# Two conditioned layers of latent attention, state-space scan, pooling and MLP

A Trainium2 kernel in raw Bass, and a series of changes to it. Each change is traced through the code, then its result is given.

The kernel runs two layers on 512 main and 256 context tokens; each projects its input, mixes it by attention, a bidirectional state-space scan and pooling, and ends in an MLP. In `mixer`, PE, ACT and DVE walk the same numbered slots: slot `t` computes the scores of attention unit `t`, finishes unit `t - 1`, and does one slice of the scan, its normalisation or the pooling. Scores go to `g[0]`; transposed probabilities, value products and the next head's q or k go to `g[1]`; the slices use `m01`, `pd` and `pmod`. Semaphores, many of them per layer, order the engines, counted per unit, chunk or group, and `link` makes DVE wait for its own completed instruction. After the slots ACT's `mix_hi` and DVE's `mix_lo` split the mixed blocks of `proj` into high and low parts for the output matmuls.

## The inputs

The reference program's inputs, by name, type and shape:

~~~text
x: float32 [1, 512, 1024]
c: float32 [1, 1024]
ctx: float32 [1, 256, 1024]
c_ctx: float32 [1024]
mod_w: float32 [2, 1024, 6144]
mod_b: float32 [2, 6144]
norm1_w: float32 [2, 1024]
norm2_w: float32 [2, 1024]
w_in: float32 [2, 1024, 2092]
conv_w: float32 [2, 4, 896]
conv_b: float32 [2, 896]
dt_bias: float32 [2, 2, 6]
a_log: float32 [2, 2, 6]
ssd_d: float32 [2, 6]
ssd_norm_w: float32 [2, 384]
q_a_norm_w: float32 [2, 256]
w_q_b: float32 [2, 256, 576]
kv_a_norm_w: float32 [2, 256]
w_kv_b: float32 [2, 256, 768]
pool_w: float32 [2, 4, 64, 64]
pool_scale: float32 [2, 256]
w_out: float32 [2, 1024, 1024]
w_mlp1: float32 [2, 1024, 4096]
w_mlp2: float32 [2, 4096, 1024]
final_norm_w: float32 [1024]
~~~

## The kernel

This version passes the check below. Parts that the changes do not touch are left out, as marked.

~~~python
from contextlib import ExitStack
import concourse.bass as bass
from concourse import mybir
F32 = mybir.dt.float32
F32R = mybir.dt.float32r
BF16 = mybir.dt.bfloat16
ALU = mybir.AluOpType
ACT = mybir.ActivationFunctionType
AX = mybir.AxisListType
P = 128
D_MODEL, SEQ, CTX_LEN, DEPTH = 1024, 512, 256, 2
T = SEQ + CTX_LEN
KB = D_MODEL // P
EPS = 1e-6
HEADS, HD, GROUPS, STATE = 6, 64, 2, 128
INNER = HEADS * HD
GH = HEADS // GROUPS
GW = GH * HD
QK_NOPE, QK_ROPE, V_HEAD = 64, 32, 64
QK_DIM = QK_NOPE + QK_ROPE
LORA = 256
D_FF = 4 * D_MODEL
NCH = T // P
XCH = SEQ // P
GAP = 8
XO = GAP
CO = GAP + SEQ + GAP
ROW = CO + CTX_LEN + GAP
SPAN = CO + CTX_LEN - XO
B_MISC, B_KVA, B_XS, B_B, B_C, B_QA, B_Z, B_POOL = 0, 1, 3, 6, 8, 10, 12, 15
NBLK = 17
CTX_BLOCKS = B_C
B_ATT = B_KVA
IN_PANELS, OUT_PANELS, FF_GROUPS = NBLK, KB, 4
LAYER_PANELS = IN_PANELS + OUT_PANELS + FF_GROUPS * 2 * KB
MOD_PANELS = 6 * KB
SH1, SC1, G1, SH2, SC2, G2 = range(6)
MOD_EARLY = KB
MOD_START = KB
MOD_IN = IN_PANELS + 1
MOD_OUT = 2 * (OUT_PANELS - 1)
MOD_PER_GROUP = MOD_PANELS // FF_GROUPS
FIRST_IN = MOD_START
FIRST_OUT = FIRST_IN + MOD_IN
FIRST_MLP = FIRST_OUT + MOD_OUT
PV = {}
# ... lines 47 to 51 left out
NPV = _at
CV = {}
# ... lines 54 to 58 left out
NCV = _at
def part_columns(part):
    return ((0, SEQ), (XO, XO + SEQ)) if part == 0 else ((SEQ, T), (CO, CO + CTX_LEN))
def chunk_at(c):
    return XO + P * c if c < XCH else CO + P * (c - XCH)
def build(nc, panels, mod_early, mod_late, x_in, cond_in, cond_rows, params, final_w, consts, masks, wqb_in, wkvb_in, poolw_in, out):
    ctx = ExitStack()
    with ctx:
# ... lines 67 to 125 left out
        DTN = NCH * 2 * HEADS
# ... lines 127 to 129 left out
        g = [ctx.enter_context(nc.psum_tensor(f"g{i}", [P, 1024], F32)) for i in range(2)]
        m01 = ctx.enter_context(nc.psum_tensor("m01", [P, 1024], F32))
        pair = ctx.enter_context(nc.psum_tensor("pair", [P, 1024], F32))
        pd, pmod = pair[:, 0:512], pair[:, 512:1024]
        def sem(name):
            return ctx.enter_context(nc.semaphore(name))
# ... lines 136 to 151 left out
        def before(L, name):
            return L * added[name]
# ... lines 154 to 161 left out
        S = [{**both_layers, **{n: sem(f"{n}_{L}") for n in names}} for L in range(DEPTH)]
        block = ctx.enter_context(nc.Block())
        def c_(name, rows=slice(0, P)):
            return cst[rows, CV[name][0]:CV[name][1]]
        def p_(L, name, i=0, n=1):
            return par[:, L, PV[name][0] + i:PV[name][0] + i + n]
        ident, ones = c_("ident"), c_("ones")
        parts = (0, 1)
        def out_parts(L):
            return (0, 1) if L < DEPTH - 1 else (0,)
        def out_tokens(L):
            return T if L < DEPTH - 1 else SEQ
        def block_parts(L, blk):
            return (0, 1) if L < DEPTH - 1 or blk < CTX_BLOCKS else (0,)
        def span(L, blk):
            return SPAN if len(block_parts(L, blk)) > 1 else SEQ
        def ctx_seen(L, blk):
            return 1 + L * IN_PANELS + min(blk + 1, IN_PANELS if L < DEPTH - 1 else CTX_BLOCKS)
        RUN_OUT, RUN_MLP = [1, 2 + FF_GROUPS], [2, 3 + FF_GROUPS]
        NORM_RUN = [0, RUN_OUT[0], RUN_MLP[0] + FF_GROUPS - 1, RUN_OUT[1], RUN_MLP[1] + FF_GROUPS - 1]
        NORMS = 2 * DEPTH + 1
        first_panel = [L * LAYER_PANELS for L in range(DEPTH)]
        LAST_PANEL = DEPTH * LAYER_PANELS - 1
        CODES = ((B_KVA, "kva_norm"), (B_QA, "qa_norm"))
        MIX = (B_Z, B_Z + 1, B_Z + 2, B_ATT, B_ATT + 1, B_ATT + 2, B_POOL, B_POOL + 1)
        MIX_ORDER = (0, 1, 2, 6, 7, 3, 4, 5)
        def hb(c):
            return proj[:, B_XS:B_XS + 3, :].rearrange("p b w -> p (b w)")[:, c * INNER:(c + 1) * INNER]
        def swapped_rows(n):
            return (rstd if n else wide[:, 0])[QK_NOPE:QK_DIM, 0:SEQ]
        def at_bank(c):
            return g[c % 2][:, 512 * (c // 2 % 2):512 * (c // 2 % 2) + INNER]
        def value_bank(c):
            return g[0][:, 512 * (c % 2):512 * (c % 2) + INNER]
        BACK = (5, 4, 3, 2, 1)
        FORW = (4, 5, 0, 1, 2, 3)
        def wanted(L):
            return [c for c in FORW if c < XCH or L < DEPTH - 1]
        def units(L):
            return [(h, c) for h in range(HEADS) for c in range(out_tokens(L) // P)]
        def slices(L):
            out = [("back", j, c) for j, c in enumerate(BACK)]
            seen = 0
            for j, c in enumerate(FORW):
                if c in wanted(L):
                    out += [("tiles0", j, c, seen), ("tiles1", j, c, seen), ("sum", j, c, seen), ("gate", j, c, seen)]
                    seen += 1
                else:
                    out.append(("state", j, c))
            out += [("norm0",), ("norm1",), ("norm2",), ("pool0",), ("pool1",)]
            return out
        def slots(L):
            return range(max(len(units(L)) + 1, len(slices(L))))
        def kchunks(c):
            return range(NCH) if c < XCH else range(XCH, NCH)
        def prepares(L, t):
            us = units(L)
            if t < len(us) and us[t][0] + 1 < HEADS and us[t][1] < 2:
                return us[t][0] + 1, us[t][1]
            return None, None
        DTI = {n: i for i, ns in enumerate((("v",), ("mag",), ("e",), ("den",), ("s",), ("s2", "csn"), ("poly", "w"), ("dt",),
                                            ("adt",), ("ecs",))) for n in ns}
        def dv(name):
            return dts[:, DTI[name], :]
        def by_chunk(name):
            return dv(name).rearrange("p (c d h) -> p c d h", c=NCH, d=2)
        def by_dir(name):
            return dv(name).rearrange("p (d c h) -> p d c h", d=2, c=NCH)
        @block.sync
        def _(sp):
            def raw_dma(n, i=0, stride=0):
                sp.wait_ge(lo_ready, n - 1 + stride * i)
                sp.dma_start(w_raw[:, n % 2], panels[bass.ds(n + stride * i, 1)].rearrange("a p k n -> p (a k) n"))\
                  .then_inc(raw_loaded[n % 2], 16)
# ... lines 236 to 240 left out
            def cond_dma():
                sp.dma_start(cond_b[:], cond_rows).then_inc(cond_loaded, 16)
            def early_dma(b):
                a, z = b * MOD_EARLY // 2, (b + 1) * MOD_EARLY // 2
                sp.dma_start(mod_raw[:, a:z], mod_early[a:z].rearrange("a p k n -> p a k n")).then_inc(early_loaded[b], 16)
# ... lines 246 to 274 left out
            sp.wait_ge(S[0]["pool_sum"], 2)
            sp.wait_ge(S[0]["gated"], len(wanted(0)))
            cond_dma()
            for j in range(OUT_PANELS):
# ... lines 279 to 298 left out
        def _(pool):
            chain = [0]
            def link(ins):
                chain[0] += 1
                ins.then_inc(pool_chain, 1)
                pool.wait_ge(pool_chain, chain[0])
# ... lines 305 to 339 left out
                def scale(k):
                    if k >= 2:
                        pool.wait_ge(ctx_lo, KB * v + k - 1)
                    nc.gpsimd.tensor_tensor(tmp[:, k % 2, a:z], xres[:, k, a:z], rstd[:, a:z], ALU.mult).then_inc(ctx_scaled, 1)
# ... lines 344 to 350 left out
            def query_weights(L):
                pool.wait_ge(panel_used, 1 + first_panel[L] + IN_PANELS)
                pool.dma_start(wqb[:], wqb_in[L]).then_inc(S[L]["q_loaded"], 16)
# ... lines 354 to 360 left out
            def ropes(L):
                s = S[L]
                R = slice(QK_NOPE, QK_DIM)
# ... lines 364 to 384 left out
        def _(act):
            A = nc.scalar.activation
            chain = [0]
            def link(ins):
                chain[0] += 1
                ins.then_inc(act_chain, 1)
                act.wait_ge(act_chain, chain[0])
            def hi_part(n, i=0, stride=0):
# ... lines 393 to 395 left out
                A(w_hi[:, n % 2], w_raw[:, n % 2], ACT.Copy).then_inc(hi_ready, 1)
            def square(run, m, W, n=None, i=0, stride=0):
                if n is not None:
                    act.wait_ge(psum_free, 1 + n + 1 + stride * i)
# ... lines 400 to 420 left out
            def evacuate_in(n, blk, i=0, stride=0):
                act.wait_ge(panel_used, 1 + n + 1 + stride * i)
                A(proj[:, bass.ds(blk + stride * i, 1), XO:XO + SEQ] if stride else proj[:, blk, XO:XO + SEQ],
                  g[n % 2][:, 0:SEQ], ACT.Copy).then_inc(psum_free, 1)
# ... lines 425 to 451 left out
            def code_rstd(L, j):
# ... lines 453 to 456 left out
                W = T if len(block_parts(L, CODES[j][0])) > 1 else SEQ
# ... lines 458 to 460 left out
            def copy_tok(L, c):
                act.wait_ge(S[L]["tok_tp"], before(L, "tok_tp") + c + 1)
                A(tok[:, c, :], m01[:, 0:5 * P], ACT.Copy).then_inc(S[L]["tok_ready"], 1)
# ... lines 464 to 486 left out
            def mixer(L):
# ... lines 488 to 495 left out
                def copy_swapped(n, src):
                    if n > 1:
                        act.wait_ge(s["rope_done"], n - 1)
                    A(swapped_rows(n), src, ACT.Copy).then_inc(s["swapped"], 1)
                def copy_value(c):
                    act.wait_ge(s["v_ready"], before(L, "v_ready") + c + 1)
                    A(vtok[:, c, :], value_bank(c), ACT.Copy).then_inc(s["v_done"], 1)
                nq = n_out // P
                def prepare(h, stage):
                    if stage == 0:
                        act.wait_ge(s["q_ready"], h + 1)
                        if h >= 2:
                            act.wait_ge(s["s_ready"], nq * (h - 1))
                        A(qT[0:QK_DIM, h % 2, 0:n_out], g[1][0:QK_DIM, 0:n_out], ACT.Copy).then_inc(s["q_copied"], 1)
                        copy_swapped(h + 1, g[1][QK_DIM:P, 0:SEQ])
                    else:
                        act.wait_ge(s["k_ready"], h + 1)
                        A(kT[0:QK_NOPE, h % 2, 0:T], g[1][0:QK_NOPE, 0:T], ACT.Copy).then_inc(s["k_copied"], 1)
# ... lines 514 to 535 left out
                sl = slices(L)
                def tiles(c, seen, gr):
                    for d in range(2):
                        t = 4 * seen + 2 * gr + d
                        act.wait_ge(s["r_ready"], t + 1)
                        if t >= 2:
                            act.wait_ge(s["m_ready"], t - 1)
                        if t >= 4 and t % 4 == 0:
                            act.wait_ge(s["ytok_ready"], seen)
                        for hh in range(GH):
                            h = GH * gr + hh
# ... lines 547 to 556 left out
                def square(slot, b):
                    to = XO + span(L, B_Z + b)
                    return A(wide[:, slot, XO:to], proj[:, B_Z + b, XO:to], ACT.Square)
                def slice_work(kind, *x):
                    if kind == "tiles0":
                        tiles(x[1], x[2], 0)
                    elif kind == "tiles1":
                        tiles(x[1], x[2], 1)
                    elif kind == "norm0":
                        act.wait_ge(s["gated"], len(wanted(L)))
                        square(0, 0)
                        square(1, 1).then_inc(s["gsq_ready"], 1)
                    elif kind == "norm1":
                        act.wait_ge(s["gsum_ready"], 1)
                        act.wait_ge(s["rope_done"], HEADS)
                        square(0, 2).then_inc(s["gsq_ready"], 1)
                        group_rstd([(m01[:, 0:n_out], 0, n_out)], 0)
                    elif kind == "norm2":
                        act.wait_ge(s["gsum_ready"], 2)
                        group_rstd([(pd[:, 0:SEQ], 0, SEQ), (pmod[:, 0:CTX_LEN], SEQ, T)][0:len(out_parts(L))], 1)
                        group_rstd([(m01[:, 0:n_out], 0, n_out)], 2)
                    elif kind in ("pool0", "pool1"):
                        b = int(kind[4:])
                        act.wait_ge(s["pool_mm"], b + 1)
                        for part in out_parts(L):
                            (a, z), (pa, pz) = part_columns(part)
                            ins = A(proj[:, B_POOL + b, pa:pz], m01[:, a:z], ACT.Copy, scale=p_(L, "pool_scale", b))
                        ins.then_inc(s["pool_done"], 1)
                for t in slots(L):
                    if 1 <= t <= len(us):
                        act.wait_ge(s["pt_ready"], t)
                        if t >= 2:
                            act.wait_ge(s["pv_ready"], t - 1)
                        A(PT[:, XCH:NCH, :], g[1][:, SEQ:T], ACT.Copy).then_inc(s["pt_act"], 1)
                    if t < len(us):
                        lo = 0 if us[t][1] < XCH else SEQ
                        act.wait_ge(s["max_ready"], t + 1)
                        if t >= 2:
                            act.wait_ge(s["pt_ready"], t - 1)
                        A(Pm[:, t % 2, lo:T], g[0][:, lo:T], ACT.Exp, bias=sm[:, t % 2, 0:1], scale=float(QK_DIM) ** -0.5,
                          accum_out=sm[:, t % 2, 1:2]).then_inc(s["p_ready"], 1)
                    for work in sl[t:t + 1]:
                        slice_work(*work)
                    h, stage = prepares(L, t)
                    if h is not None:
                        prepare(h, stage)
                def mix_hi(k):
                    for part in out_parts(L):
                        (a, z), (pa, pz) = part_columns(part)
                        ins = A(act_hi[:, k, a:z], proj[:, MIX[k], pa:pz], ACT.Copy)
                    ins.then_inc(s["mix_hi"], 1)
                if L == 0:
                    act.wait_ge(cond_loaded, 48)
                    A(cond_b[:], cond_b[:], ACT.Silu).then_inc(cond_ready, 1)
                act.wait_ge(s["pv_ready"], len(us))
                act.wait_ge(s["ssd_done"], 3)
                act.wait_ge(s["pool_done"], 2)
                mix_hi(MIX_ORDER[0])
                for c in range(0, nq, 2):
                    act.wait_ge(s["at_ready"], c + 1)
                    A(proj[:, B_ATT:B_ATT + 3, chunk_at(c):chunk_at(c) + P], at_bank(c).rearrange("p (b t) -> p b t", b=3),
                      ACT.Copy).then_inc(s["at_act"], 1)
                for k in MIX_ORDER[1:5]:
                    mix_hi(k)
                act.wait_ge(s["at_act"], (nq + 1) // 2)
                act.wait_ge(s["at_dve"], nq // 2)
                for k in MIX_ORDER[5:]:
                    mix_hi(k)
            def mlp(L):
# ... lines 626 to 629 left out
                def group(i, ex, last):
# ... lines 631 to 637 left out
                    for j in range(KB):
                        if j:
                            square(run, j - 1, n_out, out + j - 1, i, S2)
                        if not (last and j >= KB - 2):
                            hi_part(out + j + 2, i, S2)
                    square(run, KB - 1, n_out, out + KB - 1, i, S2)
# ... lines 644 to 683 left out
        def _(dve):
            TT, TS, STT = nc.vector.tensor_tensor, nc.vector.tensor_scalar, nc.vector.scalar_tensor_tensor
            chain = [0]
            def link(ins):
                chain[0] += 1
                ins.then_inc(dve_chain, 1)
                dve.wait_ge(dve_chain, chain[0])
            def lo_part(n, i=0, stride=0):
                dve.wait_ge(hi_ready, n + 1 + stride * i)
                TT(w_lo[:, n % 2], w_raw[:, n % 2], w_hi[:, n % 2].bitcast(F32), ALU.subtract).then_inc(lo_ready, 1)
            def modulation(L, seg0, seg1, used):
                dve.wait_ge(mod_step, used)
# ... lines 696 to 704 left out
            def make_gain(L, which):
                seg = (SC1 if which == 1 else SC2) * KB
                w = p_(L, "norm1" if which == 1 else "norm2", 0, KB).rearrange("p (m c) -> p m c", c=1).broadcast_to([P, KB, 2])
                link(STT(out=gain[:], in0=modv[:, L, seg:seg + KB, :], scalar=1.0, in1=w, op0=ALU.add, op1=ALU.mult))
            def add_square(run, m, W, i=0):
# ... lines 710 to 712 left out
                if m >= 2:
                    dve.wait_ge(sq_added, (KB - 1) * run + m - 1 + (KB - 1) * i)
                TT(rstd[:, 0:W], rstd[:, 0:W], sq[:, m % 2, 0:W], ALU.add).then_inc(sq_added, 1)
            def norm(v, L, which):
                shift = (SH1 if which == 1 else SH2) * KB
# ... lines 718 to 724 left out
                for k in range(KB):
# ... lines 726 to 728 left out
                    STT(out=act_lo[:, k, 0:SEQ], in0=tmp[:, k % 2, 0:SEQ], scalar=modv[:, L, shift + k, 0:1],
                        in1=act_hi[:, k, 0:SEQ].bitcast(F32), op0=ALU.add, op1=ALU.subtract).then_inc(norm_lo, 1)
            def evacuate_in(n, blk, L, i=0, stride=0):
                dve.wait_ge(panel_used, 1 + n + 1 + stride * i)
# ... lines 733 to 775 left out
            def per_head(ap):
                return ap.rearrange("p (h j) -> p h j", j=1).broadcast_to([P, HEADS, HD])
            def by_head(ap):
                return ap.rearrange("p (h j) -> p h j", j=HD)
            def weigh(L, n):
# ... lines 781 to 784 left out
                if n:
                    dve.wait_ge(s["st_ready"], n)
                TT(by_head(xw[:]), by_head(tok[:, c, 0:INNER]), per_head(by_dir("w")[:, d, c, :]), ALU.mult)\
                    .then_inc(s["xw_ready"], 1)
            def code_norm(L, j):
# ... lines 790 to 798 left out
            def mixer(L):
# ... lines 800 to 803 left out
                weigh(L, 0)
                us = units(L)
                sl = slices(L)
                def tiles(c, seen, gr):
                    dve.wait_ge(s["cb_ready"], seen + 1)
                    if seen:
                        dve.wait_ge(s["m_used"], seen)
                    for d in range(2):
                        dve.wait_ge(s["e_ready"], 4 * seen + 2 * gr + d + 1)
                        for hh in range(GH):
                            h = GH * gr + hh
                            ins = STT(out=M[:, gr, d, hh * P:(hh + 1) * P], in0=E[:, d, hh * P:(hh + 1) * P],
                                      scalar=by_chunk("dt")[:, c, d, h:h + 1], in1=pd[:, gr * P:(gr + 1) * P],
                                      op0=ALU.mult, op1=ALU.mult)
                        ins.then_inc(s["m_ready"], 1)
                def forward(j, c):
                    dve.wait_ge(s["st_ready"], len(BACK) + j + 1)
                    if j == 0:
                        link(nc.vector.tensor_copy(hf[:], pd[:, 0:INNER]))
                    else:
                        link(TT(by_head(hf[:]), by_head(hf[:]), per_head(by_chunk("mag")[:, c, 0, :]), ALU.mult))
                        link(TT(hf[:], hf[:], pd[:, 0:INNER], ALU.add))
                    dve.sem_inc(s["hf_ready"], 1)
                    weigh(L, len(BACK) + j + 1)
                def group_norm(b):
                    dve.wait_ge(s["grstd_ready"], b + 1)
                    for part in out_parts(L):
                        (a, z), (pa, pz) = part_columns(part)
                        ins = STT(out=proj[:, B_Z + b, pa:pz], in0=proj[:, B_Z + b, pa:pz], scalar=p_(L, "ssd_norm", b),
                                  in1=rstd[:, a:z], op0=ALU.mult, op1=ALU.mult)
                    ins.then_inc(s["ssd_done"], 1)
                def slice_work(kind, *x):
                    if kind == "back":
                        j, c = x
                        dve.wait_ge(s["st_ready"], j + 1)
                        src = (pd, pmod)[j % 2][:, 0:INNER]
                        if j == 0:
                            link(nc.vector.tensor_copy(hb(c - 1), src))
                        else:
                            link(TT(by_head(hb(c - 1)), by_head(hb(c)), per_head(by_chunk("mag")[:, c, 1, :]), ALU.mult))
                            link(TT(hb(c - 1), hb(c - 1), src, ALU.add))
                        dve.sem_inc(s["hb_ready"], 1)
                        weigh(L, j + 1)
                    elif kind == "state":
                        forward(*x)
                    elif kind == "tiles0":
                        tiles(x[1], x[2], 0)
                    elif kind == "tiles1":
                        tiles(x[1], x[2], 1)
                    elif kind == "sum":
                        j, c, seen = x
                        y = ytok[:]
                        if seen:
                            dve.wait_ge(s["yt_ready"], seen)
                        link(TT(by_head(y), by_head(tok[:, c, 0:INNER]), per_head(p_(L, "ssd_d", 0, HEADS)), ALU.mult))
                        dve.wait_ge(s["yoff_ready"], seen + 1)
                        for d in range(2):
                            if (d == 0 and j > 0) or (d == 1 and c < NCH - 1):
                                link(TT(by_head(E[:, d, :]), by_head(m01[:, 512 * d:512 * d + INNER]),
                                        per_head(by_dir("ecs")[:, d, c, :]), ALU.mult))
                                link(TT(y, y, E[:, d, :], ALU.add))
                    elif kind == "gate":
                        j, c, seen = x
                        if j < NCH - 1:
                            forward(j, c)
                    elif kind == "norm1":
                        group_norm(0)
                    elif kind == "norm2":
                        group_norm(1)
                        group_norm(2)
                def slice_end(kind, *x):
                    if kind in ("tiles0", "tiles1"):
                        seen, gr = x[2], int(kind[5:])
                        dve.wait_ge(s["m_ready"], 4 * seen + 2 * gr + 2)
                        TT(M[:, gr, 0], M[:, gr, 0], M[:, gr, 1], ALU.add).then_inc(s["m_sum"], 1)
                    elif kind == "sum":
                        dve.wait_ge(s["m_used"], x[2] + 1)
                        TT(ytok[:], ytok[:], pmod[:, 0:INNER], ALU.add).then_inc(s["ytok_ready"], 1)
                    elif kind == "gate":
                        j, c, seen = x
                        dve.wait_ge(s["yt_ready"], seen + 1)
                        dve.wait_ge(s["z_done"], before(L, "z_done") + 3)
                        zz = proj[:, B_Z:B_Z + 3, chunk_at(c):chunk_at(c) + P]
                        TT(zz, pmod[:, 0:3 * P].rearrange("p (b t) -> p b t", b=3), zz, ALU.mult).then_inc(s["gated"], 1)
                for t in slots(L):
                    if t < len(us):
                        lo = 0 if us[t][1] < XCH else SEQ
                        dve.wait_ge(s["s_ready"], t + 1)
                        link(nc.vector.tensor_reduce(sm[:, t % 2, 2:3], g[0][:, lo:T], AX.X, ALU.max))
                        TS(sm[:, t % 2, 0:1], sm[:, t % 2, 2:3], -float(QK_DIM) ** -0.5, None, ALU.mult).then_inc(s["max_ready"], 1)
                    if 1 <= t <= len(us):
                        h, c = us[t - 1]
                        dve.wait_ge(s["pt_ready"], t)
                        if t >= 2:
                            dve.wait_ge(s["pv_ready"], t - 1)
                        if c < XCH:
                            nc.vector.tensor_copy(PT[:, 0:XCH, :], g[1][:, 0:SEQ]).then_inc(s["pt_dve"], 1)
                        else:
                            dve.sem_inc(s["pt_dve"], 1)
                        link(nc.vector.reciprocal(sm[:, (t - 1) % 2, 3:4], sm[:, (t - 1) % 2, 1:2]))
                    for work in sl[t:t + 1]:
                        slice_work(*work)
                    if 1 <= t <= len(us):
                        dve.wait_ge(s["pv_ready"], t)
                        TS(ao[:, c, h * V_HEAD:(h + 1) * V_HEAD], g[1][:, T:T + V_HEAD], sm[:, (t - 1) % 2, 3:4], None, ALU.mult)\
                            .then_inc(s["ao_ready"], 1)
                    for work in sl[t:t + 1]:
                        slice_end(*work)
                nq = n_out // P
                for c in range(1, nq, 2):
                    dve.wait_ge(s["at_ready"], c + 1)
                    nc.vector.tensor_copy(proj[:, B_ATT:B_ATT + 3, chunk_at(c):chunk_at(c) + P],
                                          at_bank(c).rearrange("p (b t) -> p b t", b=3)).then_inc(s["at_dve"], 1)
                dve.wait_ge(s["at_ready"], nq)
                for n, k in enumerate(MIX_ORDER):
                    dve.wait_ge(s["mix_hi"], n + 1)
                    for part in out_parts(L):
                        (a, z), (pa, pz) = part_columns(part)
                        ins = TT(act_lo[:, k, a:z], proj[:, MIX[k], pa:pz], act_hi[:, k, a:z].bitcast(F32), ALU.subtract)
                    ins.then_inc(s["mix_lo"], 1)
            def block_product(q, i=0, stride=0):
                if q:
                    dve.wait_ge(mod_step, q + stride * i)
                dve.wait_ge(mod_loaded[q % 2], 16 * (q // 2 + 1) + 8 * stride * i)
                layer = int(q >= FIRST_MLP)
                m = q if q < FIRST_IN else q + KB if q < FIRST_MLP else q - FIRST_MLP
                for v in range(2):
# ... lines 931 to 933 left out
                ins.then_inc(mod_step, 1)
            def add_gated(L, n, gate, m, i=0, stride=0):
                dve.wait_ge(panel_used, 1 + n + 1 + stride * i)
                for part in out_parts(L):
                    (a, z), _ = part_columns(part)
                    ins = STT(out=xres[:, m, a:z], in0=g[n % 2][:, a:z], scalar=modv[:, L, gate * KB + m, part:part + 1],
                              in1=xres[:, m, a:z], op0=ALU.mult, op1=ALU.add)
                ins.then_inc(psum_free, 1)
            def mlp(L):
# ... lines 943 to 946 left out
                def group(i, ex, last):
                    for j in range(KB):
# ... lines 949 to 952 left out
                        STT(out=sq[:, j % 2, 0:n_out], in0=g[(n0 + j) % 2][:, 0:n_out], scalar=0.0, in1=tmp[:, j % 2, 0:n_out],
                            op0=ALU.max, op1=ALU.mult).then_inc(hid_ready, 1)
                        dve.wait_ge(hid_ready, m + 1 + KB * i)
                        dve.sem_inc(psum_free, 1)
# ... lines 957 to 1042 left out
        def _(pe):
            mm = nc.tensor.matmul
            def begin(n, free_ctx, i=0, stride=0):
                pe.wait_ge(lo_ready, n + 1 + stride * i)
                if n > 1 or stride:
                    pe.wait_ge(psum_free, 1 + max(n - 1, 0) + stride * i)
                    if free_ctx is not None:
                        pe.wait_ge(ctx_free, free_ctx + stride * i)
# ... lines 1051 to 1059 left out
            act_split, hid_split = (act_hi, act_lo), (h_hi, h_lo)
            def panel(n, rhs, want_ctx, free_ctx=None, ready=None, i=0, stride=0):
                begin(n, free_ctx, i, stride)
                for k in range(KB):
# ... lines 1064 to 1066 left out
                ins.then_inc(panel_used, 1)
            def two_panels(n, rhs, want_ctx, ready, free_ctx=(None, None), i=0, stride=0, order=range(KB)):
                begin(n, free_ctx[0], i, stride)
                for m, k in enumerate(order):
# ... lines 1071 to 1080 left out
            def early_mod(q):
                for k in range(KB):
                    ins = mm(g[1][:, 2 * q:2 * q + 2], mod_raw[:, q, k, :], cond[:, k, :], start=(k == 0), stop=(k == KB - 1))
                ins.then_inc(mod_used, 1)
            def norm_sums(v):
                W = T if v < 2 * DEPTH - 1 else SEQ
# ... lines 1087 to 1110 left out
            def mixer(L):
# ... lines 1112 to 1118 left out
                                              ident[0:12, 0:12])
                ins.then_inc(s["dt_tp"], 1)
                def value(c):
                    if c >= 2:
                        pe.wait_ge(s["v_done"], c - 1)
                    for k in range(2):
                        ins = mm(value_bank(c), proj[:, B_KVA + k, chunk_at(c):chunk_at(c) + P],
                                 wkvb[:, k, :].rearrange("p (h j) -> p h j", j=P)[:, :, QK_NOPE:P], start=(k == 0), stop=(k == 1))
                    ins.then_inc(s["v_ready"], 1)
                def prepare(h, stage, read=None):
                    if stage == 0:
                        for part in out_parts(L):
                            (a, z), (pa, pz) = part_columns(part)
                            if part and read:
                                pe.wait_ge(s["ao_ready"], read)
                            for k in range(2):
                                ins = mm(g[1][:, a:z], wqb[:, k, h * P:(h + 1) * P], proj[:, B_QA + k, pa:pz],
                                         start=(k == 0), stop=(k == 1))
                        ins.then_inc(s["q_ready"], 1)
                    else:
                        pe.wait_ge(s["swapped"], h + 2)
                        for part in parts:
                            (a, z), (pa, pz) = part_columns(part)
                            if part and read:
                                pe.wait_ge(s["ao_ready"], read)
                            for k in range(2):
                                ins = mm(g[1][0:QK_NOPE, a:z], wkvb[:, k, h * P:h * P + QK_NOPE], proj[:, B_KVA + k, pa:pz],
                                         start=(k == 0), stop=(k == 1))
                        ins.then_inc(s["k_ready"], 1)
                pe.wait_ge(s["code_ready"], 2)
                pe.wait_ge(s["q_loaded"], 16)
                prepare(0, 0)
                pe.wait_ge(s["kv_loaded"], 16)
                for c in range(3, NCH):
                    turn_chunk(L, c)
                    value(c - 3)
                    if c == 3:
                        prepare(0, 1)
                pe.wait_ge(s["adt_ready"], before(L, "adt_ready") + 1)
                adt = by_chunk("adt")
# ... lines 1159 to 1161 left out
                for c in range(3, NCH):
                    value(c)
                def bank_free(h, stage):
                    if stage == 0:
                        pe.wait_ge(s["swapped"], h + 2)
                    else:
                        pe.wait_ge(s["k_copied"], h + 1)
                def state(c, n, dst):
                    pe.wait_ge(s["xw_ready"], n + 1)
                    for gr in range(GROUPS):
                        ins = mm(dst[:, gr * GW:(gr + 1) * GW], tok[:, c, INNER + gr * P:INNER + (gr + 1) * P],
                                 xw[:, gr * GW:(gr + 1) * GW], start=True, stop=True)
                    ins.then_inc(s["st_ready"], 1)
                def tiles(c, seen, gr):
                    for d in range(2):
                        t = 4 * seen + 2 * gr + d
# ... lines 1178 to 1204 left out
                def slice_work(kind, *x):
                    if kind == "back":
                        j, c = x
                        if j >= 2:
                            pe.wait_ge(s["hb_ready"], j - 1)
                        state(c, j, (pd, pmod)[j % 2])
                    elif kind == "state":
                        j, c = x
                        if j:
                            pe.wait_ge(s["hf_ready"], j)
                        else:
                            pe.wait_ge(s["hb_ready"], len(BACK))
                        state(c, len(BACK) + j, pd)
                    elif kind == "tiles0":
                        j, c, seen = x
                        if j:
                            pe.wait_ge(s["hf_ready"], j)
                        pe.wait_ge(s["hb_ready"], len(BACK))
                        cols = slice(chunk_at(c), chunk_at(c) + P)
                        for gr in range(GROUPS):
                            ins = mm(pd[:, gr * P:(gr + 1) * P], proj[:, B_B + gr, cols], proj[:, B_C + gr, cols], start=True, stop=True)
                        ins.then_inc(s["cb_ready"], 1)
                        if seen:
                            pe.wait_ge(s["ytok_ready"], seen)
                        tiles(c, seen, 0)
                    elif kind == "tiles1":
                        tiles(x[1], x[2], 1)
                    elif kind == "sum":
                        j, c, seen = x
                        cols = slice(chunk_at(c), chunk_at(c) + P)
                        pe.wait_ge(s["e_ready"], 4 * seen + 4)
                        for d in range(2):
                            if (d == 0 and j > 0) or (d == 1 and c < NCH - 1):
                                h = hf[:] if d == 0 else hb(c)
                                for gr in range(GROUPS):
                                    ins = mm(m01[:, 512 * d + gr * GW:512 * d + (gr + 1) * GW], proj[:, B_C + gr, cols],
                                             h[:, gr * GW:(gr + 1) * GW], start=True, stop=True)
                        ins.then_inc(s["yoff_ready"], 1)
                        pe.wait_ge(s["m_sum"], 2 * seen + 2)
                        if seen:
                            pe.wait_ge(s["gated"], seen)
                        for h in range(HEADS):
                            ins = mm(pmod[:, h * HD:(h + 1) * HD], M[:, h // GH, 0, (h % GH) * P:(h % GH + 1) * P],
                                     tok[:, c, h * HD:(h + 1) * HD], start=True, stop=True)
                        ins.then_inc(s["m_used"], 1)
                    elif kind == "gate":
                        j, c, seen = x
                        if j < NCH - 1:
                            state(c, len(BACK) + j, pd)
                def slice_end(kind, *x):
                    if kind == "gate":
                        j, c, seen = x
                        pe.wait_ge(s["ytok_ready"], seen + 1)
                        for b in range(3):
                            ins = nc.tensor.transpose(pmod[:, b * P:(b + 1) * P], ytok[:, b * P:(b + 1) * P], ident)
                        ins.then_inc(s["yt_ready"], 1)
                    elif kind == "norm0":
                        pe.wait_ge(s["gsq_ready"], 1)
                        group_sums(0)
                    elif kind == "norm1":
                        pe.wait_ge(s["gsq_ready"], 2)
                        pe.wait_ge(s["grstd_ready"], 1)
                        group_sums(1)
                    elif kind in ("pool0", "pool1"):
                        b = int(kind[4:])
                        pe.wait_ge(s["pool_sum"], b + 1)
                        pe.wait_ge(s["poolw_loaded"], 16)
                        if b:
                            pe.wait_ge(s["pool_done"], 1)
                        else:
                            pe.wait_ge(s["grstd_ready"], 3)
                        for part in out_parts(L):
                            (a, z), (pa, pz) = part_columns(part)
                            ins = mm(m01[:, a:z], poolw[:, b, :], proj[:, B_POOL + b, pa:pz], start=True, stop=True)
                        ins.then_inc(s["pool_mm"], 1)
                pe.wait_ge(s["v_done"], NCH)
                pe.wait_ge(s["kr_rows"], 1)
                bank_free(0, 1)
                us = units(L)
                sl = slices(L)
                nq = n_out // P
                for t in slots(L):
                    if t < len(us):
                        h, c = us[t]
                        if t:
# ... lines 1290 to 1295 left out
                        ins.then_inc(s["s_ready"], 1)
                    if 1 <= t <= len(us):
                        h, c = us[t - 1]
                        pe.wait_ge(s["p_ready"], t)
                        if t >= 2:
                            pe.wait_ge(s["ao_ready"], t - 1)
                        if prepares(L, t - 1)[0] is not None:
                            bank_free(*prepares(L, t - 1))
                        for kc in kchunks(c):
                            ins = nc.tensor.transpose(g[1][:, kc * P:(kc + 1) * P], Pm[:, (t - 1) % 2, kc * P:(kc + 1) * P], ident)
                        ins.then_inc(s["pt_ready"], 1)
                    for work in sl[t:t + 1]:
                        slice_work(*work)
                    if 1 <= t <= len(us):
                        h, c = us[t - 1]
                        pe.wait_ge(s["pt_act"], t)
                        pe.wait_ge(s["pt_dve"], t)
                        for kc in kchunks(c):
                            ins = mm(g[1][:, T:T + V_HEAD], PT[:, kc, :], vtok[:, kc, h * V_HEAD:(h + 1) * V_HEAD],
                                     start=(kc == kchunks(c)[0]), stop=(kc == NCH - 1))
                        ins.then_inc(s["pv_ready"], 1)
                    for work in sl[t:t + 1]:
                        slice_end(*work)
                    if prepares(L, t)[0] is not None:
                        prepare(*prepares(L, t), t)
                pe.wait_ge(s["ao_ready"], len(us))
                for c in range(nq):
                    if c >= 4:
                        pe.wait_ge(s["at_dve" if c % 2 else "at_act"], c // 2 - 1)
                    for b in range(3):
                        ins = nc.tensor.transpose(at_bank(c)[:, b * P:(b + 1) * P], ao[:, c, b * P:(b + 1) * P], ident)
                    ins.then_inc(s["at_ready"], 1)
                pe.wait_ge(s["at_act"], (nq + 1) // 2)
                pe.wait_ge(s["at_dve"], nq // 2)
            def norm_block(v):
                def ready(k):
                    pe.wait_ge(norm_lo, KB * v + k + 1)
                    if v < 2 * DEPTH - 1:
                        pe.wait_ge(ctx_lo, KB * v + k + 1)
                return ready
            def mix_block(L):
                def ready(k):
                    pe.wait_ge(S[L]["mix_lo"], k + 1)
                return ready
# ... lines 1340 to 1345 left out
            for L in range(DEPTH):
# ... lines 1347 to 1350 left out
                def in_ctx(j):
                    return 1 + L * IN_PANELS + max(j - 1, 0)
                with pe.Fori(0, CTX_BLOCKS // 4) as i:
                    two_panels(in0, act_split, True, norm_block(2 * L), (in_ctx(0), in_ctx(1)), i, 4)
# ... lines 1355 to 1369 left out
                    def hidden(k):
                        pe.wait_ge(hid_lo, L * FF_GROUPS * KB + k + 1 + KB * i)
# ... lines 1372 to 1378 left out
def kernel(**inputs):
# ... lines 1380 to 1384 left out
    def blocks(w):
        w = w.reshape(w.shape[:-1] + (w.shape[-1] // P, P))
        return np.moveaxis(w, -1, 0)
    def panel_stack(w):
        n = w.shape[1] // P
        return w.reshape(KB, P, n, P).transpose(2, 1, 0, 3)
# ... lines 1391 to 1417 left out
        def put(name, v):
            params[:, L, PV[name][0]:PV[name][1]] = v
# ... lines 1420 to 1432 left out
    def const(name, v, rows=slice(0, P)):
        consts[rows, CV[name][0]:CV[name][1]] = v
# ... lines 1435 to 1469 left out
    def lora(w):
        return w.reshape(DEPTH, 2, P, w.shape[-1]).transpose(0, 2, 1, 3)
# ... lines 1472 to 1476 left out
    for name in arrays:
        arrays[name] = np.ascontiguousarray(arrays[name])
        args.append(nc.dram_tensor(name, arrays[name].shape, mybir.dt.from_np(arrays[name].dtype), kind="ExternalInput").ap())
    args.append(nc.dram_tensor("out", (P, KB, SEQ), F32, kind="ExternalOutput").ap())
# ... lines 1481 to 1484 left out
~~~

## The check

Each version is built for the chip and then run in the instruction-level simulator with its race detector on. The run must end, and the outputs must be finite and agree with the reference within bounds. A version can fail by a data race (a PSUM bank conflict among them), a semaphore race, a deadlock, NaN or inf, wrong values, a read of memory that it has not written, or a refusal by the build. The simulator fills memory that was never written with NaN and refuses most reads of bytes that still belong to an earlier tile.

## Change 1, to the kernel above

~~~diff
--- before.py
+++ after.py
@@ -816,6 +816,8 @@
                                       scalar=by_chunk("dt")[:, c, d, h:h + 1], in1=pd[:, gr * P:(gr + 1) * P],
                                       op0=ALU.mult, op1=ALU.mult)
                         ins.then_inc(s["m_ready"], 1)
+                    dve.wait_ge(s["m_ready"], 4 * seen + 2 * gr + 2)
+                    TT(M[:, gr, 0], M[:, gr, 0], M[:, gr, 1], ALU.add).then_inc(s["m_sum"], 1)
                 def forward(j, c):
                     dve.wait_ge(s["st_ready"], len(BACK) + j + 1)
                     if j == 0:
@@ -857,11 +859,14 @@
                             dve.wait_ge(s["yt_ready"], seen)
                         link(TT(by_head(y), by_head(tok[:, c, 0:INNER]), per_head(p_(L, "ssd_d", 0, HEADS)), ALU.mult))
                         dve.wait_ge(s["yoff_ready"], seen + 1)
+                        dve.wait_ge(s["m_used"], seen + 1)
                         for d in range(2):
                             if (d == 0 and j > 0) or (d == 1 and c < NCH - 1):
                                 link(TT(by_head(E[:, d, :]), by_head(m01[:, 512 * d:512 * d + INNER]),
                                         per_head(by_dir("ecs")[:, d, c, :]), ALU.mult))
                                 link(TT(y, y, E[:, d, :], ALU.add))
+                        link(TT(y, y, pmod[:, 0:INNER], ALU.add))
+                        dve.sem_inc(s["ytok_ready"], 1)
                     elif kind == "gate":
                         j, c, seen = x
                         if j < NCH - 1:
@@ -872,14 +877,7 @@
                         group_norm(1)
                         group_norm(2)
                 def slice_end(kind, *x):
-                    if kind in ("tiles0", "tiles1"):
-                        seen, gr = x[2], int(kind[5:])
-                        dve.wait_ge(s["m_ready"], 4 * seen + 2 * gr + 2)
-                        TT(M[:, gr, 0], M[:, gr, 0], M[:, gr, 1], ALU.add).then_inc(s["m_sum"], 1)
-                    elif kind == "sum":
-                        dve.wait_ge(s["m_used"], x[2] + 1)
-                        TT(ytok[:], ytok[:], pmod[:, 0:INNER], ALU.add).then_inc(s["ytok_ready"], 1)
-                    elif kind == "gate":
+                    if kind == "gate":
                         j, c, seen = x
                         dve.wait_ge(s["yt_ready"], seen + 1)
                         dve.wait_ge(s["z_done"], before(L, "z_done") + 3)
~~~

The change moves two DVE additions from slice_end into slice_work: the sum of the two directions of M, and the addition of pmod to ytok, which now precedes the ao write of its slot. Two things are to be checked: whether PE can reach the m_used increment without anything DVE issues after its new wait, and whether ytok_ready rises only after the last addition to ytok has completed.

PE's `sum` slice raises `yoff_ready`, then waits for `m_sum` at `2 * seen + 2` and, for `seen` above zero, for `gated` at `seen`; the six `pmod` matmuls follow, the last carrying `m_used`. DVE's new wait stands directly behind `dve.wait_ge(s["yoff_ready"], seen + 1)`, so PE is already past everything earlier in the slot. `tiles` adds one `m_sum` per group, so `2 * seen + 2` are posted by the two slots before, and `gated` reaches `seen` in the previous chunk's `gate` slot. Both precede the new wait in DVE's order, so nothing behind it is needed.

`m_used` at `seen + 1` covers all six matmuls, since the Trainium skill's page "PSUM — Partial Sum Buffer" states that matmuls complete in program order. `link` adds one to `dve_chain` on completion and waits for `chain[0]`. The last addition, `link(TT(y, y, pmod[:, 0:INNER], ALU.add))`, has therefore completed before `dve.sem_inc(s["ytok_ready"], 1)`. PE's `gate` transposes, which read `ytok` and overwrite `pmod`, wait for that count.

Verdict: it passes the check.

Result: the version passed the check.

## Change 2, on top of change 1

~~~diff
--- before.py
+++ after.py
@@ -1123,12 +1123,10 @@
                         ins = mm(value_bank(c), proj[:, B_KVA + k, chunk_at(c):chunk_at(c) + P],
                                  wkvb[:, k, :].rearrange("p (h j) -> p h j", j=P)[:, :, QK_NOPE:P], start=(k == 0), stop=(k == 1))
                     ins.then_inc(s["v_ready"], 1)
-                def prepare(h, stage, read=None):
+                def prepare(h, stage):
                     if stage == 0:
                         for part in out_parts(L):
                             (a, z), (pa, pz) = part_columns(part)
-                            if part and read:
-                                pe.wait_ge(s["ao_ready"], read)
                             for k in range(2):
                                 ins = mm(g[1][:, a:z], wqb[:, k, h * P:(h + 1) * P], proj[:, B_QA + k, pa:pz],
                                          start=(k == 0), stop=(k == 1))
@@ -1137,8 +1135,6 @@
                         pe.wait_ge(s["swapped"], h + 2)
                         for part in parts:
                             (a, z), (pa, pz) = part_columns(part)
-                            if part and read:
-                                pe.wait_ge(s["ao_ready"], read)
                             for k in range(2):
                                 ins = mm(g[1][0:QK_NOPE, a:z], wkvb[:, k, h * P:h * P + QK_NOPE], proj[:, B_KVA + k, pa:pz],
                                          start=(k == 0), stop=(k == 1))
@@ -1315,7 +1311,9 @@
                     for work in sl[t:t + 1]:
                         slice_end(*work)
                     if prepares(L, t)[0] is not None:
-                        prepare(*prepares(L, t), t)
+                        if t:
+                            pe.wait_ge(s["ao_ready"], t)
+                        prepare(*prepares(L, t))
                 pe.wait_ge(s["ao_ready"], len(us))
                 for c in range(nq):
                     if c >= 4:
~~~

The change removes the ao_ready waits inside PE's prepare and puts one wait on ao_ready, for t above zero, in front of the whole call. Two things are to be checked: whether DVE can reach the ao_ready increment for t without anything PE issues from that prepare onward, and whether every earlier read of g[1] has finished before prepare overwrites its columns, at t equal to zero too.

DVE's `ao` write in slot `t` needs `s_ready` at `t + 1`, `pt_ready` at `t`, its slice's counts and `pv_ready` at `t`. PE issues the slot's scores, transposes, slice work and value matmuls before `prepare`; `st_ready`, `cb_ready`, `yoff_ready` and `m_used` rise in that slice work, and `yt_ready` at `seen` in an earlier slot. ACT's copy, Exp and slice work also precede its own `prepare`, the part that waits on `q_ready` or `k_ready`. The increment does not depend on this prepare.

For `t` above zero at most three reads of `g[1]` belong to the unit that the slot finishes: ACT's copy (`pt_act`), DVE's copy (`pt_dve`), made only for `c < XCH`, and DVE's read of `g[1][:, T:T + V_HEAD]` (`ao_ready`). PE waited for the first two at `t` before the value matmuls, and the new line covers the third, in the bank that part 1 writes. ACT's q or k copies of the previous slot's `prepare` were waited for by `bank_free` before the transposes.

At `t` equal to zero neither version waits on `ao_ready`, and in the printed lines the mixer has used `g[1]` for head 0 alone. `prepare(0, 1)` waited for `swapped` at 2, and `bank_free(0, 1)` for `k_copied` at 1 before the loop. Those reads are finished.

Verdict: it passes the check.

Result: the version passed the check.

## Change 3, on top of change 2

~~~diff
--- before.py
+++ after.py
@@ -209,7 +209,8 @@
                 else:
                     out.append(("state", j, c))
             out += [("norm0",), ("norm1",), ("norm2",), ("pool0",), ("pool1",)]
-            return out
+            twos = max(0, len(out) - len(units(L)))
+            return [out[2 * n:2 * n + 2] for n in range(twos)] + [[x] for x in out[2 * twos:]]
         def slots(L):
             return range(max(len(units(L)) + 1, len(slices(L))))
         def kchunks(c):
@@ -595,7 +596,7 @@
                             act.wait_ge(s["pt_ready"], t - 1)
                         A(Pm[:, t % 2, lo:T], g[0][:, lo:T], ACT.Exp, bias=sm[:, t % 2, 0:1], scale=float(QK_DIM) ** -0.5,
                           accum_out=sm[:, t % 2, 1:2]).then_inc(s["p_ready"], 1)
-                    for work in sl[t:t + 1]:
+                    for work in sl[t] if t < len(sl) else ():
                         slice_work(*work)
                     h, stage = prepares(L, t)
                     if h is not None:
@@ -610,7 +611,6 @@
                     A(cond_b[:], cond_b[:], ACT.Silu).then_inc(cond_ready, 1)
                 act.wait_ge(s["pv_ready"], len(us))
                 act.wait_ge(s["ssd_done"], 3)
-                act.wait_ge(s["pool_done"], 2)
                 mix_hi(MIX_ORDER[0])
                 for c in range(0, nq, 2):
                     act.wait_ge(s["at_ready"], c + 1)
@@ -899,13 +899,13 @@
                         else:
                             dve.sem_inc(s["pt_dve"], 1)
                         link(nc.vector.reciprocal(sm[:, (t - 1) % 2, 3:4], sm[:, (t - 1) % 2, 1:2]))
-                    for work in sl[t:t + 1]:
+                    for work in sl[t] if t < len(sl) else ():
                         slice_work(*work)
                     if 1 <= t <= len(us):
                         dve.wait_ge(s["pv_ready"], t)
                         TS(ao[:, c, h * V_HEAD:(h + 1) * V_HEAD], g[1][:, T:T + V_HEAD], sm[:, (t - 1) % 2, 3:4], None, ALU.mult)\
                             .then_inc(s["ao_ready"], 1)
-                    for work in sl[t:t + 1]:
+                    for work in sl[t] if t < len(sl) else ():
                         slice_end(*work)
                 nq = n_out // P
                 for c in range(1, nq, 2):
@@ -1298,7 +1298,7 @@
                         for kc in kchunks(c):
                             ins = nc.tensor.transpose(g[1][:, kc * P:(kc + 1) * P], Pm[:, (t - 1) % 2, kc * P:(kc + 1) * P], ident)
                         ins.then_inc(s["pt_ready"], 1)
-                    for work in sl[t:t + 1]:
+                    for work in sl[t] if t < len(sl) else ():
                         slice_work(*work)
                     if 1 <= t <= len(us):
                         h, c = us[t - 1]
@@ -1308,7 +1308,7 @@
                             ins = mm(g[1][:, T:T + V_HEAD], PT[:, kc, :], vtok[:, kc, h * V_HEAD:(h + 1) * V_HEAD],
                                      start=(kc == kchunks(c)[0]), stop=(kc == NCH - 1))
                         ins.then_inc(s["pv_ready"], 1)
-                    for work in sl[t:t + 1]:
+                    for work in sl[t] if t < len(sl) else ():
                         slice_end(*work)
                     if prepares(L, t)[0] is not None:
                         if t:
~~~

The change puts two slices into each early slot where a layer has more slices than units, and removes ACT's wait on pool_done before mix_hi. Two things are to be checked: whether paired slices keep pd and pmod undisturbed until read, with every wait satisfiable, and whether ACT's pool1 write of proj is complete, by some remaining wait, before mix_hi reads it in each layer.

Layer 0 has 36 units and 34 slices, so `twos` is 0. Layer 1 has 24 and 28, so slots 0 to 3 hold back 0 and 1, back 2 and 3, back 4 and state 0, state 1 and `tiles0`. None of these kinds has a `slice_end` branch. Before rewriting `pd` or `pmod`, PE waits for `hb_ready` at `j - 1` in back 2 to 4, for 5 in state 0, and for `hf_ready` at 1 and 2 in state 1 and `tiles0`; DVE posts each after its linked read. The `xw_ready` that a second matmul needs comes from `weigh` in DVE's first slice, which needs nothing of PE's second slice. Both banks and waits hold. The later slices of layer 1 move up four slots; `norm1`, where ACT waits for `rope_done` at `HEADS`, is now in slot 20 and still follows the last `prepare`, in slot 17.

`pool1` runs in slot 33 of layer 0, before ACT's copies of slots 34 to 36, and in slot 23 of layer 1, before the copy of slot 24. That last copy raises `pt_act` to `len(us)`; PE's last value matmul waits for it, and ACT waits for `pv_ready` at `len(us)` before `mix_hi`. The Trainium skill's page "PSUM — Partial Sum Buffer" calls ScalarE's queue strict FIFO, so the completed copy covers the earlier `pool1` write.

Verdict: it passes the check.

Result: the version passed the check.

## Change 4, on top of change 2

~~~diff
--- before.py
+++ after.py
@@ -610,7 +610,6 @@
                     A(cond_b[:], cond_b[:], ACT.Silu).then_inc(cond_ready, 1)
                 act.wait_ge(s["pv_ready"], len(us))
                 act.wait_ge(s["ssd_done"], 3)
-                act.wait_ge(s["pool_done"], 2)
                 mix_hi(MIX_ORDER[0])
                 for c in range(0, nq, 2):
                     act.wait_ge(s["at_ready"], c + 1)
~~~

The change removes ACT's wait for pool_done to reach 2, which stood between the slot loop and the first mix_hi of the mixer. Two things are to be checked: whether in each layer another wait makes ACT's pool1 write of proj[:, B_POOL + 1] complete before mix_hi reads it, and whether DVE's mix_lo subtraction reads the pool blocks of proj only after they are written.

`pool1` on ACT writes `proj[:, B_POOL + 1]` and raises `pool_done` to 2; `mix_hi(7)` reads that block as `MIX[7]`. In layer 0, 36 units against 34 slices put `pool1` in slot 33, and ACT's copies go on to slot 36. `pv_ready` at 36 follows `pt_act` at 36, so the write is covered.

Layer 1 has 24 units and 28 slices. ACT's last PT copy is in slot 24, and `norm2`, `pool0` and `pool1` run in slots 25 to 27. `pv_ready` at 24 reaches back to slot 24, `ssd_done` at 3 to `grstd_ready` of slot 25, and PE's `pool_done` wait, for 1, to `pool0`. `at_ready` at 1 and 3 rests on `ao_ready` at 24; with `nq` 4, `c >= 4` never holds. ACT's wait on `at_act` stands behind `MIX_ORDER[1:5]`, which includes 7. No wait covers `pool1`, so the read of `proj` in `mix_hi(7)` races with it.

DVE's subtraction for block 7 waits for `mix_hi` at 5, raised when `mix_hi(7)` completes behind `pool1` on a strict FIFO queue. That place holds.

Verdict: it fails with a data race.

Result: the version failed with a data race.

~~~text
RaceCondition: Single-core race (core 0)
READ(proj_55) without proper synchronization with prior op WRITE(proj_55) which is Activation instruction #757, but this READ is only synchronized with Activation instructions through #756.
Prior Instruction I-2467 : ACT Activation wait:S[pool_mm_1]>=2 out=[dt.float32@proj_55_set+12680:[[13464, 128], [1, 512]]] in=[dt.float32@m01_set:[[1024, 128], [1, 512]], 0, dt.float32@par_64_set+245:[[276, 128], [1, 1]], 0] func=ActivationFunctionType.Copy  update:S[pool_done_1]++1
Current Instruction I-2478 : ACT Activation out=[dt.float32r@act_hi_51_set+5376:[[6144, 128], [1, 512]]] in=[dt.float32@proj_55_set+12680:[[13464, 128], [1, 512]], 0, 1, 0] func=ActivationFunctionType.Copy  update:S[mix_hi_1]++1
~~~

## Change 5, to the kernel above

~~~diff
--- before.py
+++ after.py
@@ -1139,8 +1139,6 @@
                         pe.wait_ge(s["swapped"], h + 2)
                         for part in parts:
                             (a, z), (pa, pz) = part_columns(part)
-                            if part and read:
-                                pe.wait_ge(s["ao_ready"], read)
                             for k in range(2):
                                 ins = mm(g[1][0:QK_NOPE, a:z], wkvb[:, k, h * P:h * P + QK_NOPE], proj[:, B_KVA + k, pa:pz],
                                          start=(k == 0), stop=(k == 1))
@@ -1317,7 +1315,9 @@
                     for work in sl[t:t + 1]:
                         slice_end(*work)
                     if prepares(L, t)[0] is not None:
-                        prepare(*prepares(L, t), t)
+                        if t:
+                            pe.wait_ge(s["ao_ready"], t)
+                        prepare(*prepares(L, t))
                 pe.wait_ge(s["ao_ready"], len(us))
                 for c in range(nq):
                     if c >= 4:
~~~

The change removes the ao_ready wait from stage 1 of PE's prepare, adds one before the call for t above zero, and no longer passes read, which stage 0 still tests. Two things are to be checked: whether the wait before the call protects g[1][:, T:T + V_HEAD] from both stages until DVE has read it, and whether DVE can increment ao_ready to t without that prepare.

PE's value matmuls write `g[1][:, T:T + V_HEAD]`, columns 768 to 831, and DVE's TS into `ao` reads them and raises `ao_ready` on completion. Both stages write columns within 0 to 767, but part 1, from 512 on, shares the 512-column bank with that read. `ao_ready` rises once per slot from slot 1, so `pe.wait_ge(s["ao_ready"], t)` covers unit `t - 1`, the last one issued. It precedes the whole call, hence both parts of either stage, although `read` is now `None` and stage 0's test is false. At `t` equal to zero no value matmul of this loop has been issued. The columns are protected.

DVE's increment to `t` needs `s_ready` at `t + 1`, `pt_ready` and `pv_ready` at `t`, and its slice work; PE issues its side of all of these before `prepare`. In a `sum` slot PE also waits for `m_sum` at `2 * seen + 2`, and in a `gate` slot for `ytok_ready` at `seen + 1`. DVE posts both in `slice_end` of the previous slot. ACT's copy, Exp and slice work precede its own `prepare`. The increment needs nothing from this call.

Verdict: it passes the check.

Result: the version passed the check.
